# A change to a kernel

A Trainium2 kernel in raw Bass. Each change is traced through the code before it is run; then its result is given, and at the end why.

## The inputs

From the reference program:

~~~python
D_MODEL = 1024
BATCH = 1
SEQ = 256
DEPTH = 2
MLA_HEADS = 8
MLA_NOPE = 64
MLA_ROPE = 32
MLA_V = 64
MLA_Q_RANK = 768
MLA_KV_RANK = 256
DSA_HEADS = 4
DSA_DIM = 64
IDX_HEADS = 8
IDX_DIM = 32
DSA_TOPK_MAX = 256
RET_HEADS = 4
RET_DK = 64
RET_DV = 64
RET_CHUNK = 128
D_FF = 4 * D_MODEL
ROPE_THETA = 10000.0
EPS = 1e-6
Q_BLOCK = 128
MIX_WIDTH = MLA_HEADS * MLA_V + DSA_HEADS * DSA_DIM + RET_HEADS * RET_DV
MLA_COLS = (MLA_Q_RANK, MLA_KV_RANK, MLA_ROPE)
DSA_COLS = (DSA_HEADS * DSA_DIM, DSA_DIM, DSA_DIM, IDX_HEADS * IDX_DIM, IDX_DIM, IDX_HEADS)
RET_COLS = (RET_HEADS * RET_DK, RET_HEADS * RET_DK, RET_HEADS * RET_DV, RET_HEADS * RET_DV)
SPLITS = MLA_COLS + DSA_COLS + RET_COLS
IN_WIDTH = sum(SPLITS)
DEPTH_2 = 1
ATT_PATTERNS = ((128, 1), (512, 4), (2048, 16))
N_ATT_GROUPS = 3
HEADS_PER_GROUP = 4
ATT_HEADS = N_ATT_GROUPS * HEADS_PER_GROUP
HEAD_DIM = 64
ATT_WIDTH = ATT_HEADS * HEAD_DIM
ATT_OUT_WIDTH = HEADS_PER_GROUP * HEAD_DIM
RWKV_HEADS = 8
def setup_inputs(seed=0):
    out = dict(first_inputs(seed))
    for name, value in second_inputs(seed + 1).items():
        if name != "x":
            out[name + "_2"] = value
    return out
def setup_inputs(seed=0):
    import zlib
    import numpy as np
    out = dict(_drawn_inputs(seed))
    spreads = {}
    factors = {'q_norm_gain_2': 3.31,
     'k_norm_gain_2': 5.541,
     'rwkv_ln_b_2': 4.073,
     'b_group_router_2': 56.13,
     'b_expert_router_2': 3.072}
    for name, (base, spread) in spreads.items():
        noise = np.random.default_rng([zlib.crc32(name.encode()), seed]).standard_normal(out[name].shape)
        drawn = base * np.exp(spread * noise) if base else spread * noise
        out[name] = jnp.asarray(drawn.astype(out[name].dtype))
    for name, factor in factors.items():
        out[name] = (out[name] * factor).astype(out[name].dtype)
    return out
~~~

## The kernel

This version passes the check below. Parts that the changes do not touch are left out, as marked.

~~~python
from contextlib import ExitStack
import numpy as np
import concourse.bass as bass
import concourse.mybir as mybir
from concourse.alu_op_type import AluOpType as ALU
F32 = mybir.dt.float32
ACT = mybir.ActivationFunctionType
AX = mybir.AxisListType
def col_blocks(width):
    return [(c, min(512, width - c)) for c in range(0, width, 512)]
P = 128
SEQ, D = 256, 1024
T = SEQ // P
KD = D // P
# ... lines 15 to 18 left out
QK = NOPE + ROPE
# ... lines 20 to 42 left out
EG, EPG, D_EXP = 4, 8, 512
NE = EG * EPG
# ... lines 45 to 48 left out
G_MIX, G_QKV, G_MLP, G_RET, N_GAIN = 0, 8, 16, 24, 26
# ... lines 50 to 52 left out
class Units:
    def __init__(self, full, read_act, read_dve, plan):
        self.full, self.read = full, {"A": read_act, "V": read_dve}
        self.u, last, cnt = {}, {}, {"A": 0, "V": 0}
        for stage, i, bank, eng in plan:
            banks = bank if isinstance(bank, tuple) else (bank,)
            cnt[eng] += 1
            self.u[stage, i] = (len(self.u) + 1, banks, eng, cnt[eng], [last[b] for b in banks if b in last])
            for b in banks:
                last[b] = (eng, cnt[eng])
        self.n, self.cnt = len(self.u), cnt
class UnitView:
    def __init__(self, units, eng, psum, turn=None):
        self.U, self.e, self.ps, self.turn = units, eng, psum, turn
        self.issued, self.emptied = 0, {"A": 0, "V": 0}
        self.seen = {"A": 0, "V": 0, "full": 0}
    def _at(self, per_turn, k):
        return k if self.turn is None else self.turn * per_turn + k
    def full_count(self, key):
        return self.U.u[key][0] if self.turn is None else (self.turn + 1) * self.U.n + self.U.u[key][0]
    def bank(self, key):
        banks = self.U.u[key][1]
        return self.ps[:, banks[0]:banks[-1] + 1, :].rearrange("p b w -> p (b w)")
    def begin(self, key):
        prev = self.U.u[key][4]
        for eng in "AV":
            self._wait_count(eng, max((c for e, c in prev if e == eng), default=0))
        return self.bank(key)
    def _wait_count(self, eng, idx):
        if idx > self.seen[eng]:
            self.seen[eng] = idx
            self.e.wait_ge(self.U.read[eng], self._at(self.U.cnt[eng], idx))
    def finish(self, key, ins):
        self.issued += 1
        assert self.U.u[key][0] == self.issued, (key, self.issued)
        ins.then_inc(self.U.full, 1)
    def wait_full(self, key):
        if self.U.u[key][0] > self.seen["full"]:
            self.seen["full"] = self.U.u[key][0]
            self.e.wait_ge(self.U.full, self.full_count(key))
        return self.bank(key)
    def emptied_by(self, key, ins, eng):
        n, bank, want, idx, _ = self.U.u[key]
        self.emptied[eng] += 1
        assert want == eng and idx == self.emptied[eng], (key, want, eng, idx, self.emptied)
        ins.then_inc(self.U.read[eng], 1)
    def wait_emptied(self, *keys):
        for eng in "AV":
            idx = [self.U.u[key][3] for key in keys if self.U.u[key][2] == eng]
            if idx:
                self._wait_count(eng, max(idx))
class Signal:
    def __init__(self, sem, per_turn):
        self.sem, self.per_turn = sem, per_turn
    def wait(self, eng, k, turn=None):
        eng.wait_ge(self.sem, k if turn is None else turn * self.per_turn + k)
# ... lines 109 to 120 left out
        self.per, self.last = per, held
        self.next_slot = (first_slot + len(blocks)) % SLOTS
def interleave(stage, n, banks, engs):
    return [(stage, i, banks[i % len(banks)], engs[i % len(engs)]) for i in range(n)]
# ... lines 125 to 130 left out
    plan = interleave("tr1", 4, (0, 1, 2, 3), "AV")
# ... lines 132 to 170 left out
def second_plan():
    plan = interleave("tr1", 4, (0, 1, 2, 3), "AV")
# ... lines 173 to 191 left out
    for t in range(T):
# ... lines 193 to 195 left out
        for i in range(len(LEVELS)):
            for par in range(2):
                plan.append(("X", (2 * t + par) * 8 + i, 4 * par + 1, "V"))
            for par in range(2):
                if i < len(LEVELS) - 1:
                    plan.append(("TX", (2 * t + par) * 8 + i, 4 * par + 2, "V"))
                plan.append(("XT", (2 * t + par) * 8 + i, 4 * par + 3, "A"))
        plan += [("RHS", 2 * t + par, 4 * par, "A") for par in range(2)]
        plan += [("U", 2 * t + par, 4 * par + 1, "A") for par in range(2)]
# ... lines 205 to 207 left out
    plan += interleave("oT", 2, (0, 1), "A")
    plan += interleave("yrw", 2 * T, (2, 3, 4, 5), "V")
    plan += interleave("mixT", 4, (6, 7, 0, 1), "A")
# ... lines 211 to 216 stand in the diff
    for stage, cols in (("rw", RW_BLOCKS), ("qkv", QKV_BLOCKS), ("gate", GATE_BLOCKS)):
        blocks += [((stage, b), (stage, T * b + T - 1)) for b in range(len(cols))]
    blocks += [(("att_out", 0), ("yatt", 2 * T - 1)), (("rwkv_out", 0), ("yrw", 2 * T - 1))]
# ... lines 220 to 231 stand in the diff
    c = {}
    c["ident"] = np.eye(P)
    c["causal"] = np.where(np.arange(T * P)[None, :] <= i[:, None] + P, 0.0, MASKED)
    for dim in (ROPE, DSA_E):
        inv = np.float32(ROPE_THETA) ** (-np.arange(0, dim, 2, dtype=np.float32) / np.float32(dim))
        ang = (pos[:, None] * inv[None, :]).astype(np.float32)
        for name, f in (("cos", np.cos), ("sin", np.sin)):
            c[f"{name}{dim}"] = f(ang).reshape(T, P, dim // 2).transpose(1, 0, 2).reshape(P, -1)
    gamma = np.log1p(-np.exp2(-5.0 - np.arange(RET_H)))
    dist = np.arange(T)[:, None, None] * P + i[None, None, :] - i[None, :, None]
    dec = np.where(dist >= 0, np.exp(np.maximum(dist, 0)[None] * gamma[:, None, None, None]), 0.0) * RET_E ** -0.5
    c["decay"] = dec.transpose(2, 1, 0, 3).reshape(P, -1)
    before, mid = (i[:, None] <= i[None, :]), (i < P // 2)[:, None]
# ... lines 245 to 254 left out
    c["levels"] = np.concatenate([level(m) for m in LEVELS], axis=1)
    d = np.float32(255) - np.arange(384, dtype=np.float32)
    exact = BUCKETS // 2
    far = exact + (np.log(np.maximum(d, 1) / np.float32(exact)) / np.float32(np.log(REL_MAX / exact))
                   * np.float32(BUCKETS - exact)).astype(np.int32)
    bucket = np.where(d < exact, np.maximum(d, 0), np.minimum(far, BUCKETS - 1)).astype(int)
    hot = np.zeros((P, 384))
    hot[bucket, np.arange(384)] = 1.0
    c["bucket_hot"] = hot
# ... lines 264 to 275 stand in the diff
    ROWS[_n] = (_at, _w)
    _at += _w
def pack(tables, names):
    return np.ascontiguousarray(np.concatenate([tables[n] for n in names], axis=1))
def offsets(tables, names):
    at, out = 0, {}
    for n in names:
        out[n] = (at, tables[n].shape[1])
        at += tables[n].shape[1]
    return out, at
def program(nc, io, out):
    tables = shape_tables()
    with ExitStack() as ctx:
        def sb(name, words, rows=P):
            return ctx.enter_context(nc.sbuf_tensor(name, [rows, words], F32))
        def sem(name):
            return ctx.enter_context(nc.semaphore(name))
        def sig(name, per_turn):
            return Signal(sem(name), per_turn)
# ... lines 295 to 298 left out
        hT = hTs[:].rearrange("p (k s) -> p k s", k=KD)
# ... lines 300 to 304 left out
        arena = sb("arena", 29572)
        gains = sb("gains", N_GAIN)
        stat = sb("stat", 96)
        stat2 = sb("stat2", 224)
        psum = ctx.enter_context(nc.psum_tensor("psum", [P, 8, 512], F32))
# ... lines 310 to 315 left out
        def second(name):
            o, w = second_at[name]
            return phase_c[:, o:o + w]
        ident, causal = shared("ident"), shared("causal")
        def slot(s, n=SLOT):
            return ring[:, s * SLOT:s * SLOT + n]
        def area(o, n):
            return arena[:, o:o + n]
# ... lines 324 to 336 left out
        left = area(20624, 256)
# ... lines 338 to 359 left out
        xn2 = area(8256, T * D).rearrange("p (t d) -> p t d", t=T)
# ... lines 361 to 381 left out
        core = [{n: area(21056 + 3584 * par + 512 * j, 512).rearrange("p (c s) -> p c s", c=PAIRS)
                 for j, n in enumerate(("NT", "T", "TT", "X", "Mak", "Mrb", "Mrk"))} for par in range(2)]
        rhs = [core[par]["X"].rearrange("p c s -> p (c s)")[:, 0:PAIRS * RW_E].rearrange("p (c e) -> p c e", c=PAIRS)
# ... lines 385 to 389 left out
        rw_sq = bufK.rearrange("p t (h e) -> p (t h) e", e=RW_E)
        w_route = area(29248, KD * (EG + NE)).rearrange("p (k n) -> p k n", k=KD)
        b_route = area(29536, EG + NE)
# ... lines 393 to 405 stand in the diff
        x_loaded = sem("x_loaded")
        consts_set = sem("consts_set")
        out_stored = sem("out_stored")
        slot_loaded = [sem(f"slot_loaded{s}") for s in range(SLOTS)]
        gains_loaded = sem("gains_loaded")
        LU = Units(sem("layer_unit_full"), sem("layer_emptied_act"), sem("layer_emptied_dve"), layer_plan())
        LW = WeightRing(slot_loaded, layer_weights())
        std_ready = sig("std_ready", 3)
        xn_ready = sig("xn_ready", 3 * T)
        idx_roped = sig("idx_roped", 1)
# ... lines 416 to 429 left out
        SU = Units(sem("second_unit_full"), sem("second_emptied_act"), sem("second_emptied_dve"), second_plan())
# ... lines 431 to 461 left out
        route_max, route_exp = sem("route_max"), sem("route_exp")
        pair_diff, pair_exp = sem("pair_diff"), sem("pair_exp")
        gate_ready = sem("gate_ready")
# ... lines 465 to 470 stand in the diff
                first_col = {"qkv": 0, "rw": 3 * ATT_W, "gate": 3 * ATT_W + RW_IN}[kind]
                c, w = {"rw": RW_BLOCKS, "qkv": QKV_BLOCKS, "gate": GATE_BLOCKS}[kind][b]
                return io["w_in_2"][0, :, first_col + c:first_col + c + w].rearrange("(k p) n -> p k n", p=P), KD, w
            if kind == "att_out":
                return io["w_att_out_2"][0].rearrange("(k p) n -> p k n", p=P), HPG * ATT_E // P, D
            if kind == "rwkv_out":
                return io["w_rwkv_out_2"][0].rearrange("(k p) n -> p k n", p=P), RW_W // P, D
            return io["w_out_2"][0, :, b * 512:b * 512 + 512].rearrange("(k p) n -> p k n", p=P), KD, 512
# ... lines 479 to 505 left out
        def _(sp):
            sp.dma_start(shared_c[:], io["shared_c"]).then_inc(consts_loaded, 16)
            sp.dma_start(x, io["x"][0].rearrange("(t p) d -> p t d", p=P)).then_inc(x_loaded, 16)
            sp.dma_start(phase_c[:, 0:first_w], io["first_c"]).then_inc(consts_loaded, 16)
            with sp.Fori(0, DEPTH) as l:
                units = UnitView(LU, sp, psum, l)
                for j, (name, _) in enumerate(LW.blocks):
                    s = LW.where[name][0]
                    prev = LW.prev[name]
                    if prev:
                        sp.wait_ge(LU.full, units.full_count(prev))
                    else:
                        sp.wait_ge(LU.full, l * LU.n + LU.u[LW.last[s]][0])
                    src, k, w = layer_weight(name, l)
                    sp.dma_start(slot(s, k * w).rearrange("p (k n) -> p k n", k=k), src).then_inc(slot_loaded[s], 16)
            units = UnitView(SU, sp, psum)
            for name, _ in SW.blocks:
# ... lines 523 to 525 left out
                else:
                    sp.wait_ge(LU.full, DEPTH * LU.n + LU.u[LW.last[s]][0])
                src, k, w = second_weight(name)
                sp.dma_start(slot(s, k * w).rearrange("p (k n) -> p k n", k=k), src).then_inc(slot_loaded[s], 16)
            def expert(e, j):
                for i, (w, k, n) in enumerate((("w_expert_gate_2", KD, D_EXP), ("w_expert_up_2", KD, D_EXP),
                                               ("w_expert_down_2", D_EXP // P, D))):
                    yield (moe_slot[3 * j + i].rearrange("p (k n) -> p k n", k=k),
                           io[w][0, e].rearrange("(k p) n -> p k n", p=P), 3 * j + i)
            for j in range(EPT):
# ... lines 536 to 546 stand in the diff
            sp.wait_ge(out_stored, 16)
        def weights_in(pe, ring_plan, name, turn):
            s, i = ring_plan.where[name]
            pe.wait_ge(ring_plan.loaded[s], turn * (16 * ring_plan.per[s]) + 16 * i)
        def transposes(pe, units, stage, src):
            for j in range(4):
                bank = units.begin((stage, j))
                for kk in range(2):
                    for t in range(T):
                        k = 2 * j + kk
# ... lines 557 to 559 left out
        def token_major(pe, units, key, lhs, w):
            bank = units.begin(key)
            n, k = w.shape[2], w.shape[1]
            for i in range(k):
                ins = pe.matmul(bank[:, 0:n], lhs(i), w[:, i, :], start=(i == 0), stop=(i == k - 1))
            units.finish(key, ins)
        @block.tensor
        def _(pe):
            pe.wait_ge(consts_loaded, 32)
            pe.sem_inc(LU.full, LU.n)
            with pe.Fori(0, DEPTH) as l:
# ... lines 571 to 573 left out
                xn_ready.wait(pe, T, l)
# ... lines 575 to 580 left out
                idx_roped.wait(pe, 1, l)
# ... lines 582 to 587 left out
                xn_ready.wait(pe, 2 * T, l)
# ... lines 589 to 607 left out
                dsa_roped.wait(pe, 1, l)
# ... lines 609 to 614 left out
                ret_roped.wait(pe, 1, l)
# ... lines 616 to 620 left out
                q_roped.wait(pe, 1, l)
                kfull_ready.wait(pe, 1, l)
                for t in range(T):
                    for j in range(4):
                        bank = units.begin(("mlaT", 4 * t + j))
                        src = (q, kfull)[j // 2]
# ... lines 627 to 649 left out
                def turn_probs(g):
                    probs_ready.wait(pe, g + 1, l)
# ... lines 652 to 685 left out
                ret_ready.wait(pe, 1, l)
# ... lines 687 to 692 left out
                xn_ready.wait(pe, 3 * T, l)
# ... lines 694 to 706 left out
                def ff2(b):
                    weights_in(pe, LW, ("ff2", b), l)
                    hid_ready.wait(pe, 2 * b + 2, l)
# ... lines 710 to 832 left out
            for t in range(T):
                tok = slice(t * P, (t + 1) * P)
                for par in range(2):
                    r, n = slice(RW_E * par, RW_E * (par + 1)), 2 * t + par
                    A, B, K, Rr = (rwT[j][r] for j in range(4))
# ... lines 838 to 843 left out
                for i in range(len(LEVELS)):
# ... lines 845 to 854 left out
                    for par in range(2):
                        n, m = 2 * t + par, core[par]
                        units.wait_emptied(("X", 8 * n + i))
# ... lines 858 to 922 left out
            transposes(pe, units, "mixT", gates[:, :, 0:D])
            units.wait_emptied(*(("mixT", j) for j in range(4)))
            for c in range(2):
                w = weights(("out", c))
                for t in range(T):
                    token_major(pe, units, ("wout", T * c + t), lambda k: hT[:, k, t * P:(t + 1) * P], w)
            pe.wait_ge(xn2_ready, 2 * T)
            transposes(pe, units, "tr2", xn2)
            units.wait_emptied(*(("tr2", j) for j in range(4)))
# ... lines 932 to 961 stand in the diff
            act.drain()
            for _, _, c, width in parts:
                ins = act.activation(std[:, c:c + 1], sumsq[:, c:c + 1], ACT.Sqrt, bias=eps_c, scale=1.0 / width)
            ins.then_inc(ready, 1)
        def act_transposed(act, units, stage, gain):
            for j in range(0, 4, 2):
                bank = units.wait_full((stage, j))
                for kk in range(2):
                    k = 2 * j + kk
# ... lines 971 to 980 left out
        def _(act):
            act.wait_ge(x_loaded, 16)
            act.wait_ge(consts_set, 1)
            with act.Fori(0, DEPTH) as l:
# ... lines 985 to 990 left out
                x_done.wait(act, 1, l)
                act.dma_start(gains[:], io["gains"][l]).then_inc(gains_loaded, 16)
                sums_of_squares(act, [(x[:, t, :], xn[:, t, :], t, D) for t in range(T)], std_ready.sem)
# ... lines 994 to 1001 left out
                for i, (t, heads) in enumerate(IDX_UNITS):
                    bank, n = units.wait_full(("idxS", i)), len(heads) * (t + 1) * P
                    if i >= 2:
                        rel_read.wait(act, i - 1, l)
                    else:
                        idx_roped.wait(act, 1, l)
                        kr_roped.wait(act, 1, l)
# ... lines 1009 to 1019 left out
                kr_roped.wait(act, 1, l)
# ... lines 1021 to 1033 left out
                for t in range(T):
                    for j in range(4):
                        bank = units.wait_full(("mlaT", 4 * t + j))
                        dst = (qTm, kTm)[j // 2][0:QK, 4 * (j % 2):4 * (j % 2) + 4, t * P:(t + 1) * P]
# ... lines 1038 to 1040 left out
                for i in range(NG + 1):
                    if i < NG:
                        shifted.wait(act, i + 1, l)
# ... lines 1044 to 1048 left out
                act.activation(proj[:, :, C_RG:IN_W], proj[:, :, C_RG:IN_W], ACT.Silu).then_inc(silu_ready.sem, 1)
                ret_var_ready.wait(act, 1, l)
# ... lines 1051 to 1056 left out
                sums_of_squares(act, [(x[:, t, :], xn[:, t, :], t, D) for t in range(T)], std_ready.sem)
# ... lines 1058 to 1072 left out
            x_done.wait(act, DEPTH + 1)
            act.dma_start(gains[:, 0:2 * KD], io["gains2"]).then_inc(gains2_loaded, 16)
# ... lines 1075 to 1103 left out
            act.activation(stat2[:, 0:48], stat2[:, 0:48], ACT.Sqrt, bias=eps_c, scale=1.0 / ATT_E).then_inc(qk_std, 1)
            for j in range(6):
                dst = (qT, kT)[j // 3][:, 2 * (j % 3):2 * (j % 3) + 2, :].rearrange("p c s -> p (c s)")
                empty(("qkT", j), dst, 512)
            for i in range(NA + 1):
                if i < NA:
# ... lines 1110 to 1115 left out
                    act.sem_inc(att_exp, 1)
# ... lines 1117 to 1121 left out
            for t in range(T):
                incl, excl = units.wait_full(("cum", 2 * t)), units.wait_full(("cum", 2 * t + 1))
# ... lines 1124 to 1133 left out
                act.sem_inc(exp_incl, 1)
# ... lines 1135 to 1155 left out
            for j in range(4):
                empty(("mixT", j), hT[:, 2 * j:2 * j + 2, :].rearrange("p k s -> p (k s)"), 512)
            units.wait_emptied(("wout", 2 * T - 1))
            sums_of_squares(act, x_rows(), std2_ready)
            act_transposed(act, units, "tr2", gain2(KD))
            act.wait_ge(route_max, 1)
# ... lines 1162 to 1173 stand in the diff
            m1, m2 = (b[:, 0:int(np.prod(shape[1:]))].rearrange("p (t h e) -> p t h e", t=shape[1], h=shape[2]) for b in tmp)
            e.tensor_tensor(m1, x1, sin, ALU.mult)
            e.tensor_tensor(m2, x2, sin, ALU.mult)
# ... lines 1177 to 1181 left out
            return e.tensor_tensor(x2, x2, m1, ALU.add)
# ... lines 1183 to 1190 left out
        def _(pool):
# ... lines 1192 to 1232 left out
            pool.dma_start(bias_m, bass.AP(bias_dram.tensor, 0, [[1, P], [384, ATT_H], [1, SEQ]])).then_inc(bias_loaded, 16)
            pool.wait_ge(bonus_ready, 1)
            pool.wait_ge(scaled, T)
            pool.dma_start(w_route[:, :, 0:EG], io["w_group_router_2"][0].rearrange("(k p) n -> p k n", p=P)).then_inc(route_loaded, 16)
            pool.dma_start(w_route[:, :, EG:], io["w_expert_router_2"][0].rearrange("(k p) n -> p k n", p=P)).then_inc(route_loaded, 16)
            pool.dma_start(b_route, row("b_route")).then_inc(route_loaded, 16)
            pool.tensor_tensor(pf[:, :, C_R:C_K].rearrange("p t (h e) -> p t h e", e=RW_E),
# ... lines 1240 to 1245 stand in the diff
                pool.wait_ge(core_masked, n + 1)
                pool.tensor_tensor(m["TT"], m["NT"], second("level1T").unsqueeze(1).to_broadcast([P, PAIRS, P]), ALU.mult)
                pool.tensor_tensor(m["T"], m["T"], eye, ALU.add)
                pool.drain()
                pool.tensor_tensor(m["TT"], m["TT"], eye, ALU.add).then_inc(core_start, 1)
# ... lines 1251 to 1257 left out
        def _(dve):
# ... lines 1259 to 1263 left out
            dve.sem_inc(x_done.sem, 1)
            with dve.Fori(0, DEPTH) as l:
# ... lines 1266 to 1268 left out
                def norm(k):
                    std_ready.wait(dve, k, l)
# ... lines 1271 to 1287 left out
                std_ready.wait(dve, 2, l)
# ... lines 1289 to 1343 left out
                    units.emptied_by(("S", g), dve.scalar_tensor_tensor(
                        s, bank, scale, mask.unsqueeze(1).to_broadcast([P, nh, nk]), ALU.mult, ALU.add), "V")
# ... lines 1346 to 1350 left out
                def row_sums(g):
                    nh, n = len(GROUPS[g][2]), len(GROUPS[g][2]) * (GROUPS[g][1] + 1) * P
                    probs_ready.wait(dve, g + 1, l)
# ... lines 1354 to 1386 left out
                dve.tensor_reduce(ret_var, ret_sq, AX.X, ALU.add).then_inc(ret_var_ready.sem, 1)
                ret_std_ready.wait(dve, 1, l)
# ... lines 1389 to 1392 left out
                silu_ready.wait(dve, 1, l)
# ... lines 1394 to 1396 left out
                for j in range(1, 4, 2):
                    bank = units.wait_full(("mixT", j))
                    for kk in range(2):
                        k = 2 * j + kk
                        src = bank[:, kk * SEQ:(kk + 1) * SEQ]
# ... lines 1402 to 1407 left out
                for c in range(2):
                    for t in range(T):
                        bank = units.wait_full(("wout", T * c + t))
                        xc = x[:, t, c * 512:(c + 1) * 512]
# ... lines 1412 to 1414 left out
                for i in range(2 * FFB):
                    bank = units.wait_full(("ff1", i))
                    if i >= 4:
                        hid_ready.wait(dve, i - 3, l)
                    units.emptied_by(("ff1", i), dve.tensor_scalar(relu_h[i % 4], bank, 0.0, None, ALU.max), "V")
                for u in range(2 * T):
                    t, c = u % T, u // T
                    bank = units.wait_full(("ff2", u))
                    xc = x[:, t, c * 512:(c + 1) * 512]
                    units.emptied_by(("ff2", u), dve.tensor_tensor(xc, bank, xc, ALU.add), "V")
                dve.drain()
                dve.sem_inc(x_done.sem, 1)
# ... lines 1427 to 1435 left out
            mul, add, sub = ALU.mult, ALU.add, ALU.subtract
# ... lines 1437 to 1445 left out
            scale_rows(dve, [(x[:, t, :], xn2[:, t, :], t) for t in range(T)]).then_inc(xn2_ready, T)
# ... lines 1447 to 1454 left out
            dve.sem_inc(bias_done, 1)
# ... lines 1456 to 1462 left out
            dve.tensor_tensor(pf, pf, prev, add).then_inc(pm_ready, 1)
# ... lines 1464 to 1473 left out
            dve.sem_inc(wa_in, 1)
# ... lines 1475 to 1482 left out
            dve.tensor_reduce(th(kk_n), heads(bufK), AX.X, add).then_inc(kk_ss, 1)
# ... lines 1484 to 1525 left out
            dve.tensor_reduce(th(bonus), heads(bufK), AX.X, add).then_inc(bonus_ready, 1)
            dve.drain()
            dve.sem_inc(preproc_done, 1)
            for i in range(NA + 2):
                if i < NA:
# ... lines 1531 to 1533 left out
                    dve.tensor_reduce(m, units.wait_full(("S", i))[:, 0:GRP * nk], AX.X, ALU.max)
# ... lines 1535 to 1545 left out
            for t in range(T):
# ... lines 1547 to 1555 left out
                dve.sem_inc(scaled, 1)
# ... lines 1557 to 1562 left out
            for t in range(T):
                for par in range(2):
                    n, m = 2 * t + par, core[par]
                    four = lambda key: units.wait_full(key).rearrange("p (c s) -> p c s", c=PAIRS)
                    for name, dst, mask in (("NT", "NT", "minus_strict"), ("N", "T", "minus_level1"), ("Mak", "Mak", "minus_strict"),
                                            ("Mrb", "Mrb", "incl"), ("Mrk", "Mrk", "incl")):
                        bank = four((name, n))
                        units.emptied_by((name, n), dve.tensor_tensor(m[dst], bank, every(mask), mul), "V")
                        if name == "N":
                            dve.drain()
                            dve.sem_inc(core_masked, 1)
# ... lines 1574 to 1578 left out
                        units.emptied_by(key, dve.tensor_tensor(core[par]["X"], bank, level, mul), "V")
# ... lines 1580 to 1583 left out
                            units.emptied_by(key, dve.tensor_tensor(a, bank, a, add), "V")
# ... lines 1585 to 1587 left out
                    units.emptied_by(key, dve.tensor_copy(rw_o[:, t * RW_H + par:(t + 1) * RW_H:2, :], bank), "V")
# ... lines 1589 to 1608 left out
            dve.tensor_reduce(rw_var, rw_sq, AX.X, add).then_inc(gn_ss, 1)
# ... lines 1610 to 1628 left out
            dve.tensor_tensor(gates[:, :, 0:D], gates[:, :, 0:D], gates[:, :, D:2 * D], add).then_inc(mixed, 1)
            for c in range(2):
                for t in range(T):
                    bank = units.wait_full(("wout", T * c + t))
                    xc = x[:, t, c * 512:(c + 1) * 512]
                    units.emptied_by(("wout", T * c + t), dve.tensor_tensor(xc, bank, xc, add), "V")
            dve.wait_ge(std2_ready, 3)
            scale_rows(dve, [(x[:, t, :], xn2[:, t, :], t) for t in range(T)]).then_inc(xn2_ready, T)
            dve_transposed(dve, units, "tr2", gain2(KD))
            dve.wait_ge(route_loaded, 48)
            for t in range(T):
                bank = units.wait_full(("route", t))
                units.emptied_by(("route", t), dve.tensor_tensor(logits[:, t, :], bank[:, 0:EG + NE], b_route, add), "V")
# ... lines 1642 to 1645 left out
            def first_of(values, n, m, hot, tmp):
                rank = second("rank")[:, EPG - n:EPG].unsqueeze(1).to_broadcast([P, T, n])
# ... lines 1648 to 1658 left out
            shifted_g, hot_g, tmp_g = tn(ra[0], EG), tn(ra[1], EG), tn(ra[7], EG)
            glog, elog = logits[:, :, 0:EG], logits[:, :, EG:].rearrange("p t (g e) -> p t g e", g=EG)
            first_of(glog, EG, best, hot_g, tmp_g)
            dve.tensor_tensor(shifted_g, glog, best.unsqueeze(2).to_broadcast([P, T, EG]), sub).then_inc(route_max, 1)
            full = ra[2].rearrange("p (t g e) -> p t g e", t=T, g=EG)
            dve.tensor_tensor(full, elog, hot_g.unsqueeze(3).to_broadcast([P, T, EG, EPG]), mul)
            dve.drain()
            chosen, hot1, hot2, tmp_e = tn(ra[3], EPG), tn(ra[4], EPG), tn(ra[6], EPG), tn(ra[7], EPG)
# ... lines 1667 to 1677 left out
            dve.tensor_reduce(total, shifted_g, AX.X, add)
            dve.wait_ge(pair_exp, 1)
            dve.tensor_scalar(best, diff, 1.0, None, add)
            dve.drain()
            dve.tensor_tensor(total, total, best, mul)
            dve.drain()
            dve.reciprocal(first1, total)
# ... lines 1685 to 1717 stand in the diff
    from concourse.bass_utils import run_bass_kernel_spmd as run
    nc = bacc.Bacc("TRN2", target_bir_lowering=False, num_devices=1)
    tables = shape_tables()
    arrays = {name: np.ascontiguousarray(a) for name, a in inputs.items() if name not in SMALL}
    cols = lambda a: np.asarray(a).reshape(DEPTH, -1, P).transpose(0, 2, 1)
    arrays["gains"] = np.ascontiguousarray(np.concatenate(
        [cols(inputs[n]) for n in ("g_mix", "g_q", "g_kv", "g_mlp", "g_ret")], axis=2))
    arrays["gains2"] = np.ascontiguousarray(np.concatenate(
        [np.asarray(inputs[n]).reshape(-1, P).T for n in ("norm1_gain_2", "norm2_gain_2")], axis=1))
# ... lines 1727 to 1736 left out
~~~

## The check

Each version is built for the chip and then run in the instruction-level simulator with its race detector on. The run must end, and the outputs must be finite and agree with the reference within bounds. A version can fail by a data race, a semaphore race, a deadlock, NaN or inf, wrong values, a read of memory that it has not written, or a refusal by the build. The simulator fills memory that was never written with NaN and refuses most reads of bytes that still belong to an earlier tile. The race detector takes semaphore waits and drains, with what follows from them, as order. Queue order serves between TensorE's matmuls and transposes, except in the row-tile case below; on another engine it does not order a compute instruction's write after an earlier compute instruction's read, whatever the distance. It also counts as data races, when nothing orders them, two engines on one PSUM bank and 32-partition quadrant, reads included; two matmuls from different row tiles of one tiling mode into one bank and quadrant; and two Pool instructions in which different Q7 cores both read or both write the same 16 partitions, the cores being counted from each operand's start partition. A wait on an engine's compute instruction covers its earlier compute instructions. Most reads of SBUF or PSUM bytes last written under another tensor's name are refused, padding included.

## Change 1, to the kernel above

~~~diff
--- before.py
+++ after.py
@@ -211,6 +211,7 @@
     plan += interleave("wout", 2 * T, (2, 3, 4, 5), "V")
     plan += interleave("tr2", 4, (6, 7, 0, 1), "AV")
     plan += interleave("route", T, (2, 3), "V")
+    plan += interleave("rank", T + 1, (4, 5, 6), "V")
     return plan
 def second_weights():
     blocks = []
@@ -220,12 +221,14 @@
     return blocks + [(("out", c), ("wout", T * c + T - 1)) for c in range(2)]
 EPT = 2
 MOE_SLOTS = 3 * EPT
+SLOTS_E = 64
+PASSES = SEQ // SLOTS_E
+TURNS = NE // EPT
 def moe_plan():
-    plan = []
-    for j in range(EPT):
-        plan += [(("g", "u")[i % 2], 2 * j + i // 2, i % 4, "AV"[i % 2]) for i in range(4)]
-        plan += [("y", 4 * j + i, 4 + i, "V") for i in range(4)]
-    return plan
+    plan = [("gx", 0, 4, "V"), ("gx", 1, 5, "V"), ("gt", 0, 6, "A")]
+    plan += [("gu", j, (7, 4)[j], "V") for j in range(EPT)]
+    plan += [("d", j, (5, 6)[j], "A") for j in range(EPT)]
+    return plan + [("yt", 0, 7, "A"), ("yt", 1, 4, "V")]
 def shape_tables():
     pos = np.arange(SEQ, dtype=np.float32)
     i = np.arange(P)
@@ -264,12 +267,13 @@
     for g, (win, dil) in enumerate(PATTERNS):
         hot[BUCKETS + g * HPG:BUCKETS + (g + 1) * HPG] = np.where((d >= 0) & (d <= win) & (d % dil == 0), 0.0, MASKED)
     c["flip"] = np.eye(P)[::-1]
+    c["places"] = np.tile(np.arange(SLOTS_E), (P, 1))
     c["rank"] = np.tile(np.arange(EPG, 0, -1), (P, 1))
     return {k: np.ascontiguousarray(v, dtype=np.float32) for k, v in c.items()}
 SHARED = ("ident", "causal")
 FIRST = ("cos32", "sin32", "cos64", "sin64", "decay")
 SECOND = ("cum_incl", "cum_excl", "halves", "minus_strict", "incl", "minus_level1", "level1T", "levels",
-          "bucket_hot", "flip", "rank")
+          "bucket_hot", "flip", "places", "rank")
 ROWS, _at = {}, 0
 for _n, _w in (("mu", RW_IN), ("w0", RW_W), ("a0", RW_W), ("k_k", RW_W), ("k_a", RW_W), ("r_k", RW_W), ("ln_w", RW_W),
                ("ln_b", RW_W), ("q_gain", GRP * ATT_E), ("k_gain", GRP * ATT_E), ("g_final", D), ("b_route", EG + NE)):
@@ -393,13 +397,25 @@
         logits = area(21056, T * (EG + NE)).rearrange("p (t n) -> p t n", t=T)
         ra = [area(21200 + 64 * j, T * NE) for j in range(8)]
         moe_slot = [ring[:, s * SLOT:(s + 1) * SLOT] for s in range(SLOTS)] + [area(j * SLOT, SLOT) for j in range(2)]
-        hidT = [area(12352 + 1024 * j, 1024).rearrange("p (f s) -> p f s", f=4) for j in range(EPT)]
-        silu_g = [area(14400 + 512 * j, 512) for j in range(2 * EPT)]
+        xe = area(12352, KD * P).rearrange("p (k n) -> p k n", k=KD)
+        hidT = area(13376, EPT * 4 * SLOTS_E).rearrange("p (j f n) -> p j f n", j=EPT, f=4)
+        silu_g = area(13888, EPT * 4 * SLOTS_E).rearrange("p (j w) -> p j w", j=EPT)
+        yT = area(14400, KD * P).rearrange("p (k j n) -> p k j n", k=KD, j=EPT)
+        y_rows = area(15424, D)
+        take = area(16448, T * P).rearrange("p (t j n) -> p t j n", t=T, j=EPT)
+        give = area(16704, T * P).rearrange("p (t j n) -> p t j n", t=T, j=EPT)
+        giveT = area(16960, SEQ)
+        place = area(17216, PASSES * NE * T).rearrange("p (q e t) -> p q e t", q=PASSES, t=T)
+        gate_tab = area(17472, PASSES * NE * T).rearrange("p (q e t) -> p q e t", q=PASSES, t=T)
+        zeros, ones = area(17728, P), area(17856, P)
+        taken = area(17984, T * NE).rearrange("p (t e) -> p t e", t=T)
+        place_now, gate_now = (stat2[:, 180 + 4 * j:184 + 4 * j].rearrange("p (e t) -> p e t", t=T) for j in range(2))
+        fullest = stat2[:, 192:196]
+        turns_f = stat2[:, 196:197]
+        turns_i = ctx.enter_context(nc.sbuf_tensor("turns_i", [P, 1], mybir.dt.int32))
         qk_ss = stat2[:, 0:48].rearrange("p (j t h) -> p j t h", j=2, t=T)
         kk_n, bonus, rw_mean, rw_var = (stat2[:, 48 + 16 * j:64 + 16 * j] for j in range(4))
         sdec = stat2[:, 112:116]
-        gate32 = stat2[:, 116:180].rearrange("p (e t) -> p e t", t=T)
-        gate_now = stat2[:, 180:180 + EPT * T].rearrange("p (e t) -> p e t", t=T)
         gn_eps_c = stat2[:, 190:191]
         bias_dram = nc.dram_tensor("bias_by_distance", (ATT_H, 384), F32).ap()
         consts_loaded = sem("consts_loaded")
@@ -465,6 +481,12 @@
         EU = Units(sem("moe_unit_full"), sem("moe_emptied_act"), sem("moe_emptied_dve"), moe_plan())
         moe_loaded = [sem(f"moe_loaded{s}") for s in range(MOE_SLOTS)]
         moe_done = sem("moe_done")
+        fills_ready = sem("fills_ready")
+        taken_ready = sem("taken_ready")
+        places_ready = sem("places_ready")
+        take_ready = sig("take_ready", 1)
+        silu_done = sig("silu_done", EPT)
+        FU = Units(sem("final_unit_full"), sem("final_emptied_act"), sem("final_emptied_dve"), interleave("acc", 2 * T, (0, 1, 2, 3), "V"))
         def second_weight(name):
             kind, b = name
             if kind in ("rw", "qkv", "gate"):
@@ -536,11 +558,12 @@
                 for dst, src, s in expert(j, j):
                     units.wait_full(SW.last[s] if s < SLOTS else ("oT", 1))
                     sp.dma_start(dst, src).then_inc(moe_loaded[s], 16)
-            with sp.Fori(1, NE // EPT) as turn:
+            sp.wait_ge(places_ready, 1)
+            with sp.Fori(1, sp.value_load(turns_i[0:1, 0:1], min_val=TURNS, max_val=TURNS * PASSES)) as turn:
+                first_expert = turn % TURNS * EPT
                 for j in range(EPT):
-                    for i, (dst, src, s) in enumerate(expert(turn * EPT + j, j)):
-                        last = ("u", 2 * j + 1) if i < 2 else ("y", 4 * j + 3)
-                        sp.wait_ge(EU.full, turn * EU.n + EU.u[last][0])
+                    for i, (dst, src, s) in enumerate(expert(first_expert + j, j)):
+                        sp.wait_ge(EU.full, turn * EU.n + EU.u[("gu", "gu", "d")[i], j][0])
                         sp.dma_start(dst, src).then_inc(moe_loaded[s], 16)
             sp.wait_ge(moe_done, 1)
             sp.dma_start(out[0].rearrange("(t p) d -> p t d", p=P), x).then_inc(out_stored, 16)
@@ -932,30 +955,72 @@
             pe.wait_ge(route_loaded, 48)
             for t in range(T):
                 token_major(pe, units, ("route", t), lambda k: hT[:, k, t * P:(t + 1) * P], w_route)
-            units.wait_emptied(*(("route", t) for t in range(T)))
+            pe.wait_ge(fills_ready, 1)
+            pe.wait_ge(taken_ready, 1)
+            for i in range(T + 1):
+                bank = units.begin(("rank", i))[:, 0:NE]
+                left = [ones] * i + [second("incl")] if i < T else [ones] * T
+                for s, m in enumerate(left):
+                    ins = pe.matmul(bank, m, taken[:, s, :], start=(s == 0), stop=(s == len(left) - 1))
+                units.finish(("rank", i), ins)
+            units.wait_emptied(*(("route", t) for t in range(T)), *(("rank", i) for i in range(T + 1)))
+            final = UnitView(FU, pe, psum)
+            for u in range(2 * T):
+                pe.matmul(final.bank(("acc", u)), zeros, second("levels")[:, 0:512], start=True, stop=False)
             pe.sem_inc(EU.full, EU.n)
-            with pe.Fori(0, NE // EPT) as turn:
+            pe.wait_ge(places_ready, 1)
+            with pe.Fori(0, pe.value_load(turns_i[0:1, 0:1], min_val=TURNS, max_val=TURNS * PASSES)) as turn:
                 units = UnitView(EU, pe, psum, turn)
                 def arrived(s, k):
                     pe.wait_ge(moe_loaded[s], turn * 16 + 16)
                     return moe_slot[s].rearrange("p (k n) -> p k n", k=k)
+                take_ready.wait(pe, 1, turn)
+                for i in range(2):
+                    bank = units.begin(("gx", i))
+                    for kk in range(4):
+                        k = 4 * i + kk
+                        for t in range(T):
+                            ins = pe.matmul(bank[:, kk * P:(kk + 1) * P], xn2[:, t, k * P:(k + 1) * P],
+                                            take[:, t, :, :].rearrange("p j n -> p (j n)"), start=(t == 0), stop=(t == T - 1))
+                    units.finish(("gx", i), ins)
+                bank = units.begin(("gt", 0))
+                for t in range(T):
+                    ins = pe.transpose(bank[:, t * P:(t + 1) * P], give[:, t, :, :].rearrange("p j n -> p (j n)"), ident)
+                units.finish(("gt", 0), ins)
+                units.wait_emptied(("gx", 0), ("gx", 1))
+                n = 4 * SLOTS_E
                 for j in range(EPT):
-                    wg, wu = arrived(3 * j, KD), arrived(3 * j + 1, KD)
+                    bank = units.begin(("gu", j))
                     for i in range(2):
-                        for name, w in (("g", wg), ("u", wu)):
-                            bank = units.begin((name, 2 * j + i))
-                            for f in range(2):
-                                c = 2 * i + f
-                                for k in range(KD):
-                                    ins = pe.matmul(bank[:, f * SEQ:(f + 1) * SEQ], w[:, k, c * P:(c + 1) * P], hT[:, k, :],
-                                                    start=(k == 0), stop=(k == KD - 1))
-                            units.finish((name, 2 * j + i), ins)
-                    wd = arrived(3 * j + 2, D_EXP // P)
-                    units.wait_emptied(("u", 2 * j + 1))
-                    for u in range(2 * T):
-                        t, c = u // 2, u % 2
-                        token_major(pe, units, ("y", 4 * j + u), lambda f: hidT[j][:, f, t * P:(t + 1) * P],
-                                    wd[:, :, c * 512:(c + 1) * 512])
+                        w = arrived(3 * j + i, KD)
+                        for f in range(4):
+                            o = bank[:, i * n + f * SLOTS_E:i * n + (f + 1) * SLOTS_E]
+                            for k in range(KD):
+                                ins = pe.matmul(o, w[:, k, f * P:(f + 1) * P], xe[:, k, j * SLOTS_E:(j + 1) * SLOTS_E],
+                                                start=(k == 0), stop=(k == KD - 1))
+                    units.finish(("gu", j), ins)
+                for j in range(EPT):
+                    w = arrived(3 * j + 2, D_EXP // P)
+                    units.wait_emptied(("gu", j))
+                    bank = units.begin(("d", j))
+                    for k in range(KD):
+                        for f in range(4):
+                            ins = pe.matmul(bank[:, k * SLOTS_E:(k + 1) * SLOTS_E], w[:, f, k * P:(k + 1) * P], hidT[:, j, f, :],
+                                            start=(f == 0), stop=(f == 3))
+                    units.finish(("d", j), ins)
+                units.wait_emptied(*(("d", j) for j in range(EPT)))
+                for i in range(2):
+                    bank = units.begin(("yt", i))
+                    for kk in range(4):
+                        ins = pe.transpose(bank[:, kk * P:(kk + 1) * P], yT[:, 4 * i + kk, :, :].rearrange("p j n -> p (j n)"), ident)
+                    units.finish(("yt", i), ins)
+                units.wait_emptied(("gt", 0), ("yt", 0), ("yt", 1))
+                for u in range(2 * T):
+                    t, c = u // 2, u % 2
+                    pe.matmul(final.bank(("acc", u)), giveT[:, t * P:(t + 1) * P], y_rows[:, c * 512:(c + 1) * 512],
+                              start=False, stop=False)
+            for u in range(2 * T):
+                final.finish(("acc", u), pe.matmul(final.bank(("acc", u)), zeros, second("levels")[:, 0:512], start=False, stop=True))
         def sums_of_squares(act, parts, ready):
             for rows, scratch, c, _ in parts:
                 act.activation(scratch, rows, ACT.Square, accum_out=sumsq[:, c:c + 1])
@@ -1162,12 +1227,20 @@
             act.activation(ra[0][:, 0:T * EG], ra[0][:, 0:T * EG], ACT.Exp).then_inc(route_exp, 1)
             act.wait_ge(pair_diff, 1)
             act.activation(ra[5][:, 0:T], ra[5][:, 0:T], ACT.Exp).then_inc(pair_exp, 1)
-            with act.Fori(0, NE // EPT) as turn:
+            act.wait_ge(places_ready, 1)
+            with act.Fori(0, act.value_load(turns_i[0:1, 0:1], min_val=TURNS, max_val=TURNS * PASSES)) as turn:
                 units = UnitView(EU, act, psum, turn)
+                bank = units.wait_full(("gt", 0))
+                units.emptied_by(("gt", 0), act.activation(giveT, bank[:, 0:SEQ], ACT.Copy), "A")
                 for j in range(EPT):
-                    for i in range(2):
-                        bank = units.wait_full(("g", 2 * j + i))
-                        units.emptied_by(("g", 2 * j + i), act.activation(silu_g[2 * j + i], bank, ACT.Silu), "A")
+                    bank = units.wait_full(("gu", j))
+                    act.activation(silu_g[:, j, :], bank[:, 0:4 * SLOTS_E], ACT.Silu).then_inc(silu_done.sem, 1)
+                for j in range(EPT):
+                    bank = units.wait_full(("d", j))
+                    units.emptied_by(("d", j), act.activation(
+                        yT[:, :, j, :], bank.rearrange("p (k n) -> p k n", k=KD), ACT.Copy), "A")
+                bank = units.wait_full(("yt", 0))
+                units.emptied_by(("yt", 0), act.activation(y_rows[:, 0:512], bank, ACT.Copy), "A")
         def rotate(e, x1, x2, cos, sin, tmp):
             shape = x1.shape
             cos, sin = (a.unsqueeze(2).to_broadcast(shape) for a in (cos, sin))
@@ -1240,6 +1313,8 @@
                                pf[:, :, C_V:C_XW].rearrange("p t (h e) -> p t h e", e=RW_E),
                                bonus.rearrange("p (t h) -> p t h", t=T).unsqueeze(3).to_broadcast([P, T, RW_H, RW_E]),
                                ALU.mult).then_inc(bonus_v, 1)
+            pool.memset(zeros, 0.0)
+            pool.memset(ones, 1.0).then_inc(fills_ready, 1)
             eye = ident.unsqueeze(1).to_broadcast([P, PAIRS, P])
             for n, (t, par) in enumerate(CORE):
                 m = core[par]
@@ -1685,33 +1760,71 @@
             dve.drain()
             dve.tensor_tensor(second1, first1, diff, mul)
             dve.drain()
+            dve.tensor_tensor(tmp_e, hot1, hot2, add)
+            dve.drain()
+            spread_e = lambda a, t: a[:, t, :].unsqueeze(1).to_broadcast([P, EG, EPG])
+            spread_g = lambda t: hot_g[:, t, :].unsqueeze(2).to_broadcast([P, EG, EPG])
+            for t in range(T):
+                ins = dve.tensor_tensor(taken[:, t, :].rearrange("p (g e) -> p g e", g=EG), spread_g(t), spread_e(tmp_e, t), mul)
+            ins.then_inc(taken_ready, 1)
             dve.tensor_tensor(hot1, hot1, first1.unsqueeze(2).to_broadcast([P, T, EPG]), mul)
             dve.tensor_tensor(hot2, hot2, second1.unsqueeze(2).to_broadcast([P, T, EPG]), mul)
             dve.drain()
             dve.tensor_tensor(hot1, hot1, hot2, add)
             dve.drain()
             for t in range(T):
-                dve.tensor_tensor(gate32[:, :, t].rearrange("p (g e) -> p g e", g=EG),
-                                  hot_g[:, t, :].unsqueeze(2).to_broadcast([P, EG, EPG]),
-                                  hot1[:, t, :].unsqueeze(1).to_broadcast([P, EG, EPG]), mul)
-            dve.drain()
-            with dve.Fori(0, NE // EPT) as turn:
+                for q_ in range(PASSES):
+                    dve.tensor_tensor(gate_tab[:, q_, :, t].rearrange("p (g e) -> p g e", g=EG), spread_g(t), spread_e(hot1, t), mul)
+            for t in range(T):
+                bank = units.wait_full(("rank", t))
+                units.emptied_by(("rank", t), dve.tensor_tensor(taken[:, t, :], bank[:, 0:NE], taken[:, t, :], mul), "V")
+            bank = units.wait_full(("rank", T))
+            units.emptied_by(("rank", T), dve.tensor_reduce(fullest[:, 0:1], bank[:, 0:NE], AX.X, ALU.max), "V")
+            dve.drain()
+            for t in range(T):
+                for q_ in range(PASSES):
+                    dve.tensor_scalar(place[:, q_, :, t], taken[:, t, :], -1.0 - q_ * SLOTS_E, None, add)
+            for q_ in range(1, PASSES):
+                dve.tensor_scalar(fullest[:, q_:q_ + 1], fullest[:, 0:1], q_ * SLOTS_E + 0.5, float(TURNS), ALU.is_gt, mul)
+            dve.drain()
+            dve.tensor_reduce(turns_f, fullest[:, 1:PASSES], AX.X, add)
+            dve.drain()
+            dve.tensor_scalar(turns_i[:], turns_f, float(TURNS), None, add)
+            dve.drain()
+            dve.sem_inc(places_ready, 1)
+            dve.wait_ge(places_ready, 1)
+            places = second("places")
+            table = lambda a, turn: a.rearrange("p q e t -> p (q e) t")[:, bass.ds(turn * EPT, EPT), :]
+            with dve.Fori(0, dve.value_load(turns_i[0:1, 0:1], min_val=TURNS, max_val=TURNS * PASSES)) as turn:
                 units = UnitView(EU, dve, psum, turn)
-                dve.tensor_copy(gate_now, gate32[:, bass.ds(turn * EPT, EPT), :])
+                dve.tensor_copy(place_now, table(place, turn))
+                dve.tensor_copy(gate_now, table(gate_tab, turn))
                 dve.drain()
+                for t in range(T):
+                    for j in range(EPT):
+                        at, g = place_now[:, j, t:t + 1], gate_now[:, j, t:t + 1]
+                        dve.tensor_scalar(take[:, t, j, :], places, at, None, ALU.is_equal)
+                        ins = dve.tensor_scalar(give[:, t, j, :], places, at, g, ALU.is_equal, mul)
+                ins.then_inc(take_ready.sem, 1)
+                for i in range(2):
+                    bank = units.wait_full(("gx", i)).rearrange("p (k n) -> p k n", k=4)
+                    norm2 = gains[:, KD + 4 * i:KD + 4 * i + 4].unsqueeze(2).to_broadcast([P, 4, P])
+                    units.emptied_by(("gx", i), dve.tensor_tensor(xe[:, 4 * i:4 * i + 4, :], bank, norm2, mul), "V")
                 for j in range(EPT):
-                    for i in range(2):
-                        bank = units.wait_full(("u", 2 * j + i))
-                        units.wait_emptied(("g", 2 * j + i))
-                        units.emptied_by(("u", 2 * j + i), dve.tensor_tensor(
-                            hidT[j][:, 2 * i:2 * i + 2, :].rearrange("p f s -> p (f s)"), bank, silu_g[2 * j + i], mul), "V")
-                    for u in range(2 * T):
-                        t, c = u // 2, u % 2
-                        bank = units.wait_full(("y", 4 * j + u))
-                        xc = x[:, t, c * 512:(c + 1) * 512]
-                        units.emptied_by(("y", 4 * j + u), dve.scalar_tensor_tensor(
-                            xc, bank, gate_now[:, j, t:t + 1], xc, mul, add), "V")
+                    bank = units.wait_full(("gu", j))
+                    silu_done.wait(dve, j + 1, turn)
+                    units.emptied_by(("gu", j), dve.tensor_tensor(
+                        hidT[:, j, :, :].rearrange("p f n -> p (f n)"), bank[:, 4 * SLOTS_E:8 * SLOTS_E], silu_g[:, j, :], mul), "V")
+                bank = units.wait_full(("yt", 1))
+                units.emptied_by(("yt", 1), dve.tensor_copy(y_rows[:, 512:D], bank), "V")
                 dve.drain()
+            final = UnitView(FU, dve, psum)
+            for u in range(2 * T):
+                t, c = u // 2, u % 2
+                bank = final.wait_full(("acc", u))
+                xc = x[:, t, c * 512:(c + 1) * 512]
+                final.emptied_by(("acc", u), dve.tensor_tensor(xc, bank, xc, add), "V")
+            dve.drain()
             dve.sem_inc(moe_done, 1)
 def kernel(**inputs):
     import concourse.bacc as bacc
~~~

### Trace

1. Hunks in order.
- second_plan: T+1 = 3 "rank" units, banks 4, 5, 6, reader V.
- moe_plan: gx0 bank 4, gx1 5, gt 6, gu0 7, gu1 4, d0 5, d1 6, yt0 7, yt1 4; EU.n = 9. PASSES = 4, TURNS = 16.
- Tables: "places" [128, 64] joins SECOND, so phase_c grows by 64 words.
- Buffers: xe to taken at arena words 12352..18048; stat2 columns 180..197; int32 turns_i; gate32 removed.
- Semaphores: fills_ready, taken_ready, places_ready, take_ready, silu_done, three for FU (banks 0..3).
- SP: trip count from turns_i, expert index modulo TURNS, new reload waits.
- PE: rank matmuls, acc opened in banks 0..3, new loop body, acc closed.
- ACT: new loop, copies and Silu.
- Pool: two memsets.
- DVE: taken, gate_tab, place, turns_i, new loop, final add into x.

2. Layout. xe 12352..13376, hidT ..13888, silu_g ..14400, yT ..15424, y_rows ..16448, take ..16704, give ..16960, giveT ..17216, place ..17472, gate_tab ..17728, zeros ..17856, ones ..17984, taken ..18048. They are disjoint. xn2 is 8256..10304 and moe_slot areas start at 0; SLOT and the sizing of phase_c are left out. stat2: place_now 180..184, gate_now 184..188, gn_eps_c 190, fullest 192..196, turns_f 196, all under 224.

3. Name `left`. The outer `left = area(20624, 256)` is shadowed by `left = [ones] * i + ...` inside the PE function, which makes it local for the whole function. A use of `left` earlier in that body would raise at build time. Most of the PE body is left out; no printed line uses it.

4. Pool memsets. `pool.memset(zeros, 0.0)` and `pool.memset(ones, 1.0).then_inc(fills_ready, 1)` write words 17728..17984, both from partition 0, so the same cores own the same partitions. They come after `pool.wait_ge(bonus_ready, 1)`, `pool.wait_ge(scaled, T)` and the tensor_tensor on `pf`, and before the CORE loop. Does an RWKV-phase buffer live at those words? The printed `core` buffers begin at 21056. The areas of pf, prev, bufK, rwT and gates are in lines left out. With RW_IN above 1536 and T = 2, pf alone exceeds 3000 words, and the arena below 20624 is shared by these buffers, so an overlap is plausible but is not shown. There is no drain between the pf operation and the memsets. Zeros and ones must also survive the later writes to gates and rw_o until the matmuls that read them. This point stays open.

5. Rank units. i=0 gives [incl]; i=1 gives [ones, incl]; i=2 gives [ones, ones]. Each output is [128, 32] with start on the first matmul. PE waits `taken_ready`. DVE overwrites `taken[:, t, :]` after `wait_full(("rank", t))`. For t=0 that wait is for SU.full at rank 0 only. But rank 1 runs `pe.matmul(bank, ones, taken[:, 0, :])`, and rank 2 reads taken[:, 0] and taken[:, 1].

6. Is the write to taken[:, 0] ordered after those PE reads? DVE's sequence after `ins.then_inc(taken_ready, 1)`: two multiplies, drain, add, drain, eight gate_tab writes, then `units.wait_full(("rank", 0))` and `tensor_tensor(taken[:, 0, :], bank, taken[:, 0, :], mul)`. The only PE knowledge is the increment on the rank-0 matmul, which covers earlier PE instructions only. From the other side, `units.begin(("rank", 1))` waits on the previous reader of bank 5, ("wout", 3), long since emptied; rank 2 on bank 6 waits on ("tr2", 0), read by ACT. Neither refers to rank 0's emptying. So PE's reads in ranks 1 and 2 and DVE's write of taken[:, 0, :] have no order either way. Likewise the t=1 write follows only rank 1, while rank 2 reads taken[:, 1, :]. `wait_full(("rank", T))` comes after both writes. This is a write against read race on SBUF, present on every schedule by the detector's rule; if the write lands first, the counts would be wrong too.

7. Neighbours on DVE before that. `dve.tensor_tensor(tmp_e, hot1, hot2, add)` is followed by a drain before hot1 and hot2 are rewritten. The taken writes read tmp_e and hot_g, neither rewritten next. The first taken write against the second: DVE never waits on taken_ready, but the drain after the hot multiplies separates them. fullest[:, 0:1] is drained before use; turns_f and turns_i each follow a drain. These close.

8. Trip count. fullest ≤ 256; thresholds 64.5, 128.5, 192.5 add 16 each, so turns lies in 16..64, matching min_val and max_val. The table index `turn * EPT` reaches 126 + 2 = 128 = PASSES·NE. All four engines wait `places_ready` before value_load, and the increment follows a drain. The int32 output of tensor_scalar goes to SBUF; whether the builder takes value_load and `turn % TURNS` is not printed.

9. Acc banks. PE opens banks 0..3 after `wait_emptied` of route (2, 3) and rank; banks 0, 1 were last tr2, waited earlier. The loop's start=True matmuls hit only banks 4..7, so the written-bits of acc stay set. Groups inside gx, gu and d are sequential and each is complete before the next start.

10. Loop banks, turn 0 and turn n. `begin(("gx", 0))` has no prev, but the prior turn's `wait_emptied(("gt", 0), ("yt", 0), ("yt", 1))` covers the last A and V readers (A count 4, V count 5). In gu, ACT reads the bank, increments silu_done, and DVE waits `silu_done.wait(dve, j + 1, turn)` before its read, so one engine is on the bank at a time. d0 on bank 5 waits gx1; yt0 on bank 7 waits gu0's DVE read, which follows Silu.

11. Loop SBUF. take and give of turn n+1 are written after DVE's `wait_full(("yt", 1))` of turn n, covering gx and gt. giveT is rewritten after gt of turn n+1 is full, which covers turn n's acc matmuls; y_rows likewise. silu_g rewriting follows gu full, after take_ready, after DVE's end-of-turn drain.

12. SP. EU.full starts at 9, so unit k of turn m gives 9(m+1)+k. At turn 1 SP waits 9 + 4 for gu0, which is turn 0's gu0, the last reader of both gate and up slots. At the last turn 15 it waits 135 + 7 for d1 of turn 14. `arrived` waits turn·16+16 per slot. No cycle forms.

13. Weighing. The race of step 6 is shown by printed lines and holds on every schedule, before the expert loop starts. Ahead of it in time stand only unseen possibilities: a build error from `left` or value_load, and a memset overlap, which would itself most likely be a data race. The forecast is a data race on `taken` between the DVE multiply and the PE rank matmuls.

Verdict before the run: it fails with a data race (chance of passing: 4 in 100).

### Result

The version failed with a data race.

~~~text
RaceCondition: Single-core race (core 0)
WRITE(arena) without proper synchronization with prior op READ(arena) which is PE instruction #2663, but this WRITE is only synchronized with PE instructions through #2660.
Prior Instruction I-2821 :  PE Matmult out=[dt.float32@psum_set+3072:[[4096, 128], [1, 32]]] in=[dt.float32@arena_set+17984:[[29572, 128], [1, 32]], dt.float32@arena_set+17856:[[29572, 128], [1, 128]]] start_tensor_calc=True stop_tensor_calc=False tile_size=(128, 128) tile_position=(0, 0) 
Current Instruction I-5123 : DVE TensorTensor wait:S[second_unit_full]>=209 out=[dt.float32@arena_set+17984:[[29572, 128], [1, 32]]] in=[dt.float32@psum_set+2048:[[4096, 128], [1, 32]], dt.float32@arena_set+17984:[[29572, 128], [1, 32]]] op=AluOpType.mult  update:S[second_emptied_dve]++1
~~~

## Trying a fix

Step 6 already found this fault. The DVE multiply, released at `second_unit_full` 209, is rank 0's write of `taken[:, 0, :]` at 17984. It knows PE only through #2660, while #2663 is rank 2's first matmul into bank 6. The writes need the wait for the last rank unit first.

~~~diff
--- before.py
+++ after.py
@@ -1776,4 +1776,5 @@
                 for q_ in range(PASSES):
                     dve.tensor_tensor(gate_tab[:, q_, :, t].rearrange("p (g e) -> p g e", g=EG), spread_g(t), spread_e(hot1, t), mul)
+            units.wait_full(("rank", T))
             for t in range(T):
                 bank = units.wait_full(("rank", t))
~~~

Unit 211 completes after every PE read of `taken`, so both in-place multiplies now follow all of them, and the later `wait_full` calls add nothing. No deadlock arises: ranks use banks 4, 5 and 6, and none waits for a rank to be emptied; the reader counts keep their order. What may still show is the never-reached expert loop: its register-held trip count, left-out arena neighbours of `zeros` and `ones`, or sums kept open in banks 0 to 3. A pass is more likely than not. Chance of passing: 77 in 100.

The patched version passed the check.

The pass confirms that the race on `taken` is gone and that the loop the first run never reached builds and runs clean; the patched version was not run on a chip. The patch cures the fault with no surplus order, since the last rank unit reads both halves. It gives up overlapping the first multiply with the later rank matmuls, which a separate destination buffer would keep.

## Why change 1 failed

The rule, from the check's race detector: a write must be ordered, by a semaphore wait or what follows from one, after another engine's earlier reads of the same bytes. Of PE's matmuls, a full bank proves only its own and earlier ones. Before the change there was no rank stage, and `taken` did not exist.

A run on a chip could give wrong values: the Trainium skill, Trainium Architecture — The Big Picture, states that engines run independently and that unsynchronized access to shared memory is a real hazard. An early write would feed products instead of 0/1 flags into the counts (not run).

The trace in hindsight. The forecast was right, by the real cause; steps 5 and 6 decided it and hold. One phrase overreaches: step 12 calls turn 15 the last, which holds only when the trip count is 16, while step 8 allows up to 64; its wait arithmetic holds for every turn. Steps 2, 3 and 4 left points resting on left-out lines. The failing version built, which settles the doubts on `left`, value_load and `turn % TURNS`. The patched version keeps the memsets unchanged and passes, so the overlap doubt of step 4 raised no report in the simulator. The second pair in step 6, the t=1 write against rank 2's read of `taken[:, 1, :]`, is closed by the same added wait.

To carry over. When an engine overwrites a matmul input in place after waiting for one unit's result, list every matmul that must still read the old values; the write must be ordered after the last of them, by a wait on it or on something that follows it. A wait on the unit whose bank is being emptied is enough only if no such reader comes after that unit.
